# A change to a kernel

A Trainium2 kernel in raw Bass. Each change is traced through the code before it is run; then its result is given, and at the end why.

## The inputs

From the reference program:

~~~python
D_MODEL = 1024
BATCH = 1
SEQ = 1024
DEPTH = 2
D_MIX = D_MODEL
A_WIDTH = D_MIX // 2
A_GROUPS = 8
A_GDIM = A_WIDTH // A_GROUPS
CHUNK = 128
B_HEADS = 8
HEAD_DIM = (D_MIX - A_WIDTH) // B_HEADS
B_WIDTH = B_HEADS * HEAD_DIM
IDX_HEADS = 8
IDX_DIM = HEAD_DIM
TOPK_MAX = 256
Q_BLOCK = 128
ROPE_THETA = 10000.0
LN_EPS = 1e-5
ALPHA = (2.0 * DEPTH) ** 0.25
BETA = (8.0 * DEPTH) ** -0.25
SPLITS = (A_WIDTH, A_WIDTH, A_WIDTH, B_WIDTH, HEAD_DIM, HEAD_DIM, B_WIDTH,
          IDX_HEADS * IDX_DIM, IDX_DIM, IDX_HEADS)
D_IN = sum(SPLITS)
SPLIT_POINTS = tuple(int(p) for p in np.cumsum(SPLITS)[:-1])
DEPTH_2 = 1
GRID_W = 64
PLE_DIM = 256
ATT_HEADS = 8
ATT_KV_HEADS = 2
HEAD_DIM_2 = 128
DN_HEADS = 8
DN_DK = 128
DN_DV = 128
CONV_K = 5
CHUNK_2 = 64
EPS = 1e-6
ATT_W = ATT_HEADS * HEAD_DIM_2
KV_W = ATT_KV_HEADS * HEAD_DIM_2
DN_KW = DN_HEADS * DN_DK
DN_VW = DN_HEADS * DN_DV
_drawn_inputs = setup_inputs
def setup_inputs(seed=0):
    out = dict(first_inputs(seed))
    for name, value in second_inputs(seed + 1).items():
        if name != "x":
            out[name + "_2"] = value
    return out
def setup_inputs(seed=0):
    import zlib
    import numpy as np
    out = dict(_drawn_inputs(seed))
    spreads = {}
    factors = {'v_norm_g': 8.0,
     'v_norm_b': 8.0,
     'b_spatial': 8.0,
     'norm_pre_2': 2.885,
     'q_norm_2': 8.0,
     'k_norm_2': 8.0,
     'dn_norm_2': 21.26,
     'norm_post_2': 13.985,
     'ple_norm_2': 18.176}
    for name, (base, spread) in spreads.items():
        noise = np.random.default_rng([zlib.crc32(name.encode()), seed]).standard_normal(out[name].shape)
        drawn = base * np.exp(spread * noise) if base else spread * noise
        out[name] = __import__('jax').numpy.asarray(drawn.astype(out[name].dtype))
    for name, factor in factors.items():
        out[name] = (out[name] * factor).astype(out[name].dtype)
    return out
~~~

## The kernel

This version passes the check below. Parts that the changes do not touch are left out, as marked.

~~~python
from contextlib import ExitStack
import numpy as np
import concourse.bass as bass
from concourse import mybir
F32 = mybir.dt.float32
F32R = mybir.dt.float32r
I32 = mybir.dt.int32
U32 = mybir.dt.uint32
ALU = mybir.AluOpType
ACT = mybir.ActivationFunctionType
AX = mybir.AxisListType.X
P = 128
# ... lines 13 to 76 left out
class Core:
    def __init__(self, nc, t, keep):
        self.nc, self.t, self.keep, self.n = nc, t, keep, 0
        self.sems = []
        self.out_stored = [nc.alloc_semaphore(f"out_stored{i}") for i in range(3)]
# ... lines 82 to 163 left out
class FirstTile:
    def __init__(self, k, ctx, l):
# ... lines 166 to 174 left out
        (self.s_x, self.s_w, self.s_st, self.s_mv, self.s_pow, self.s_rstd, self.s_xn, self.s_xT, self.s_hf) = (
# ... lines 176 to 184 left out
    def stats(self, dve):
        dve.wait_ge(self.s_x, 16)
        for i in range(2):
            dve.bn_stats(self.st[:, i, :], self.x[:, i * HALF:(i + 1) * HALF]).then_inc(self.s_st, 1)
        dve.wait_ge(self.s_st, 2)
# ... lines 190 to 211 left out
class InputsAhead:
    def __init__(self, k, ctx):
# ... lines 214 to 221 left out
        (self.s_np, self.s_sx, self.s_pow, self.s_rx, self.s_xn, self.s_xT, self.s_hf, self.s_hi, self.s_lo, self.s_st,
# ... lines 223 to 279 left out
    def store_h(self, sp):
        sp.wait_ge(self.s_hf, 1)
        sp.dma_start(self.k.t["hTd"][:, :, 0:P], self.hf[:, :].rearrange("p (c q) -> p c q", q=P)).then_inc(self.s_st, 16)
# ... lines 283 to 293 left out
        whole = k.sb(ctx, "whole", [P, 2, NT, HD // 2], I32)
# ... lines 295 to 571 left out
def stage_select(k, l, h, block):
# ... lines 573 to 584 left out
    with ExitStack() as ctx:
        ring = h.qs[:, :, :].rearrange("p r (x n) -> p r x n", x=2)
        RING, STAGING, LEAD, TMP = HEADS, 3, 2, 4
# ... lines 588 to 609 left out
        s_st = [k.sem(f"stored{i}") for i in range(TMP)]
# ... lines 611 to 690 left out
        def _(act):
# ... lines 692 to 705 left out
            def store(u):
# ... lines 707 to 713 left out
                act.dma_start(dst, tmp[u % TMP][:, :]).then_inc(s_st[u % TMP], 16)
            def evacuate(units):
                for u in units:
                    c, m = divmod(u, NT)
                    act.wait_ge(s_mm, u + 1)
                    if u >= TMP:
                        act.wait_ge(s_st[u % TMP], 16 * (u // TMP))
# ... lines 721 to 814 left out
            for i in BLOCKS:
                keys = (i + 1) * P
                o = SC_OFF[i - FREE_BLOCKS]
                acc = h.score[:, o:o + keys]
                for hd in range(HEADS):
                    dve.wait_ge(s_relu, n + 1)
                    if hd:
                        dve.wait_ge(s_acc, n)
                        dve.scalar_tensor_tensor(acc, rbuf[n % 2][:, 0:keys], h.widx[:, i, hd:hd + 1], acc,
                                                 ALU.mult, ALU.add).then_inc(s_acc, 1)
                    else:
                        dve.tensor_scalar(acc, rbuf[n % 2][:, 0:keys], h.widx[:, i, hd:hd + 1], None,
                                          ALU.mult).then_inc(s_acc, 1)
                    n += 1
                dve.wait_ge(s_acc, n)
                link(dve.tensor_tensor(acc[:, i * P:keys], acc[:, i * P:keys], k.cst[:, C_CAUS:C_CAUS + P], ALU.add))
            spans = [h.score[:, SC_OFF[b]:SC_OFF[b + 1]] for b in range(NB)]
            sizes = [SC_OFF[b + 1] - SC_OFF[b] for b in range(NB)]
            def count(op, scalars, blocks):
                for b in blocks:
                    s1 = scalars if isinstance(scalars, float) else scalars[:, b:b + 1]
                    ins = dve.tensor_scalar(junk[:, SC_OFF[b]:SC_OFF[b + 1]], spans[b], s1, 0.0, op, ALU.add,
                                            accum_out=cnt[:, b:b + 1])
                link(ins)
            def finish(blocks):
                cols = slice(blocks[0], blocks[-1] + 1)
                thr = cur[:, :].bitcast(F32)
                link(dve.tensor_tensor(thr[:, cols], thr[:, cols], sgn[:, cols], ALU.mult))
                for b in blocks:
                    ins = dve.tensor_scalar(spans[b], spans[b], sgn[:, b:b + 1], None, ALU.mult)
                link(ins)
                count(ALU.is_gt, thr, blocks)
                link(dve.tensor_scalar(need[:, cols], cnt[:, cols], -1.0, float(TOP), ALU.mult, ALU.add))
                equal, rank = rbuf
                for b in blocks:
                    m = sizes[b]
                    link(dve.tensor_scalar(equal[:, 0:m], spans[b], thr[:, b:b + 1], None, ALU.is_equal))
                    link(dve.tensor_tensor_scan(rank[:, 0:m], equal[:, 0:m], equal[:, 0:m], 0.0, ALU.add, ALU.max))
                    link(dve.scalar_tensor_tensor(equal[:, 0:m], rank[:, 0:m], need[:, b:b + 1], equal[:, 0:m],
                                                  ALU.is_le, ALU.mult))
                    link(dve.scalar_tensor_tensor(equal[:, 0:m], spans[b], thr[:, b:b + 1], equal[:, 0:m],
                                                  ALU.is_gt, ALU.add))
                    link(dve.tensor_scalar(spans[b], equal[:, 0:m], -1.0, -NEG, ALU.add, ALU.mult))
            count(ALU.is_ge, 0.0, range(NB))
            link(dve.tensor_scalar(cnt[:, :], cnt[:, :], float(TOP), None, ALU.is_ge))
            for b in range(NB):
                other = float(sizes[b] - TOP + 1)
                ins = dve.tensor_scalar(need[:, b:b + 1], cnt[:, b:b + 1], float(TOP) - other, other, ALU.mult, ALU.add)
            link(dve.tensor_scalar(sgn[:, :], cnt[:, :], 2.0, -1.0, ALU.mult, ALU.add))
            for b in reversed(range(NB)):
                ins = dve.tensor_scalar(spans[b], spans[b], sgn[:, b:b + 1], None, ALU.mult)
            link(ins)
            both = h.score[:, SC_OFF[OWN]:SC_OFF[NB]]
            for b in range(2):
                dve.tensor_scalar(wneed[:, b:b + 1], need[:, OWN + b:OWN + b + 1], 2.0, -float(sizes[OWN + b]),
                                  ALU.mult, ALU.add)
            link(dve.tensor_scalar(low.bitcast(U32), both.bitcast(U32), 0xFFFF, None, ALU.bitwise_and))
            link(dve.tensor_tensor(key[:, :].bitcast(U32), both.bitcast(U32), low.bitcast(U32), ALU.bitwise_xor))
            dve.tensor_copy(low, low.bitcast(I32))
            dve.tensor_copy(key[:, :], key[:, :].bitcast(I32)).then_inc(s_key, 1)
            own = range(OWN)
            link(dve.memset(cur[:, :], 0))
            for bit in range(30, -1, -1):
                link(dve.tensor_scalar(cand[:, 0:OWN], cur[:, 0:OWN], 1 << bit, None, ALU.bitwise_or))
                count(ALU.is_ge, cand[:, :].bitcast(F32), own)
                link(dve.tensor_tensor(kept[:, 0:OWN], cnt[:, 0:OWN], need[:, 0:OWN], ALU.is_ge))
                link(dve.copy_predicated(cur[:, 0:OWN], kept[:, 0:OWN], cand[:, 0:OWN]))
            dve.wait_ge(s_rest, 1)
            finish(own)
            dve.wait_ge(s_found, 1)
            dve.tensor_scalar(cand[:, OWN:NB].bitcast(I32), whigh[:, :], -1.0, 32768.0, ALU.mult, ALU.add)
            link(dve.tensor_scalar(kept[:, OWN:NB].bitcast(I32), wlow[:, :], -1.0, 0.5, ALU.mult, ALU.add))
            link(dve.tensor_tensor(cur[:, OWN:NB], cand[:, OWN:NB], kept[:, OWN:NB], ALU.bitwise_or))
            finish(range(OWN, NB))
        done = Store()
        done.s_mm, done.early, done.all = s_mm, PRE_TILES, NT * len(CHUNKS)
        done.s_lo, done.slices = s_lo, PRE + SLICES
        done.s_ev, done.s_st, done.TMP = s_ev, s_st, TMP
    return done
def stage_attend(k, l, h, block, done, following):
# ... lines 895 to 901 stand in the diff
    ROWS = GH // 2 * P
    with ExitStack() as ctx:
        zb = [k.sb(ctx, f"zb{i}_{l}", [P, 4, P]) for i in range(2)]
        yb = [k.sb(ctx, f"yb{i}_{l}", [P, 4, P]) for i in range(2)]
        ya = [k.sb(ctx, f"ya{i}_{l}", [P, 4, P]) for i in range(VT)]
        free_bias = k.sb(ctx, f"free_bias_{l}", [P, FREE_BLOCKS * P])
        pm = [k.sb(ctx, f"pm{i}_{l}", [P, SEQ]) for i in range(PM)]
        pT = [k.sb(ctx, f"pT{i}_{l}", [P, NT, 2, GH // 2, P]) for i in range(2)]
        mx = k.sb(ctx, f"mx_{l}", [P, N])
        nm = k.sb(ctx, f"nm_{l}", [P, N])
        rs = k.sb(ctx, f"rs_{l}", [P, N])
        ri = k.sb(ctx, f"ri_{l}", [P, N])
        gq = [k.sb(ctx, f"gq{i}_{l}", [P, HALF]) for i in range(2)]
        sq = [k.sb(ctx, f"gsq{i}_{l}", [P, HEADS, 2, HD]) for i in range(2)]
        cosq = k.sb(ctx, f"gcos_{l}", [P, HEADS, 2, HD // 2])
        sinq = k.sb(ctx, f"gsin_{l}", [P, HEADS, 2, HD // 2])
        za = [k.sb(ctx, f"gza{i}_{l}", [P, HALF]) for i in range(2)]
        ws = k.sb(ctx, f"ws_{l}", [P, GROUPS, P])
        gv = k.sb(ctx, f"gv_{l}", [P, VT, HALF])
        wmT = k.sb(ctx, f"wmT_{l}", [P, GROUPS, P])
        bs = k.sb(ctx, f"bs_{l}", [P, GROUPS])
        vg = k.sb(ctx, f"vg_{l}", [P, 2, A_W])
        uz = k.sb(ctx, f"guz_{l}", [P, VT, HALF])
        st = k.sb(ctx, f"gst_{l}", [P, VT, 6])
        mv = k.sb(ctx, f"gmv_{l}", [P, 2, VT, 2])
        rstd = k.sb(ctx, f"grstd_{l}", [P, 2, VT])
        power = k.sb(ctx, f"gpow_{l}", [P, VT])
        s_qk, s_msk, s_nm, s_exp, s_ri, s_T, s_pT, s_pv, s_km, s_zs, s_y, s_ch = (k.sem(n) for n in (
            "scores", "masked", "neg_max", "exps", "inverse_sums", "turned", "turned_kept", "values", "mix_kept",
            "z_times_values", "y_b", "dve_chain"))
        s_in, s_hi, s_lo, s_mv, s_rstd, s_vc, s_vg, s_vn, s_uz, s_wm, s_mix, s_pow = (k.sem(n) for n in (
            "inputs", "q_hi", "q_lo", "mean_var", "rstd", "v_centred", "v_scaled", "v_normed", "u_times_z", "w_masked",
            "mixed", "power"))
        s_q = [k.sem(f"q_loaded{i}") for i in range(2)]
        s_zb = [k.sem(f"zb_loaded{i}") for i in range(2)]
        s_za = [k.sem(f"za_loaded{i}") for i in range(2)]
        s_v, s_u, s_ws = k.sem("v_loaded"), k.sem("u_loaded"), k.sem("w_spatial_loaded")
        s_bst = [k.sem(f"y_b_stored{i}") for i in range(2)]
        s_ast = [k.sem(f"y_a_stored{i}") for i in range(2)]
        def parts(p):
            return [range(a, min(a + 4, TILE[p] + 1)) for a in range(0, TILE[p] + 1, 4)]
        def q_after(n):
            return n // HEADS + 2 if n % HEADS == 6 and n // HEADS + 2 < NT else None
        def y_after(n):
            i, hd = divmod(n, HEADS)
            return VT * (i // 3 - 1) + hd - 2 if i in (4, 7) and 2 <= hd < 2 + VT else None
        def mix_after(n):
            i, hd = divmod(n, HEADS)
            return (i // 3 - 1, hd // 2) if i in (3, 6) and hd % 2 == 0 else None
        def values_after(n):
            return (n // GH - 1, n % GH - 1) if n >= GH and n % GH else None
        turn_at, extra_at = [6], []
        for n in range(N):
            extra_at.append(turn_at[n] + len(parts(n // HEADS)))
            turn_at.append(extra_at[n] + (2 if q_after(n) is not None else 0) + (1 if y_after(n) is not None else 0))
        def q_turn(m):
            return 4 * m if m < 2 else extra_at[HEADS * (m - 2) + 6]
        def y_turn(m):
            b, j = divmod(m, VT)
            return extra_at[HEADS * (4 + 3 * b) + 2 + j]
        @block.sync
        def _(sp):
            def load_q(m):
                if m >= 2:
                    sp.wait_ge(s_lo, m - 1)
                sp.dma_start(gq[m % 2][:, :], t["pj"][0, :, TILE[m], :]).then_inc(s_q[m % 2], 16)
            def load_zb(i):
                if i >= 2:
                    sp.wait_ge(s_y, 2 * (i - 1))
                cols = slice(TILE[i] * P, (TILE[i] + 1) * P)
                sp.dma_start(zb[i % 2][:, :, :], t["pj_zbT"][:, :, cols]).then_inc(s_zb[i % 2], 16)
            def load_za(m):
                if m >= 2:
                    sp.wait_ge(s_uz, m - 1)
                sp.dma_start(za[m % 2][:, :], t["pj"][2, :, m, :]).then_inc(s_za[m % 2], 16)
            def load_v(b):
                if b:
                    sp.wait_ge(s_mix, 4 * b)
                sp.dma_start(gv[:, :, :], t["pj"][1, :, VT * b:VT * (b + 1), :]).then_inc(s_v, 16)
            def load_u(b):
# ... lines 982 to 984 left out
            def store_b(i):
                sp.wait_ge(s_y, 2 * (i + 1))
                cols = slice(TILE[i] * P, (TILE[i] + 1) * P)
# ... lines 988 to 992 left out
            for i in range(done.TMP):
                sp.wait_ge(done.s_st[i], 16 * (NT // done.TMP))
# ... lines 995 to 1000 left out
            for i in range(done.TMP):
                sp.wait_ge(done.s_st[i], 16 * (done.all // done.TMP))
# ... lines 1003 to 1012 left out
            for i in range(NT):
# ... lines 1014 to 1033 left out
                if i == 6:
# ... lines 1035 to 1038 left out
                    for p in range(following.LEAD):
                        m = following.ORDER[p]
                        sp.wait_ge(s_ast[m % 2], 16 * (m // 2 + 1))
                        sp.wait_ge(s_bst[TILE.index(m) % 2], 16 * (TILE.index(m) // 2 + 1))
# ... lines 1043 to 1045 left out
        def _(pe):
            ident = k.cst[:, C_ID:C_ID + P]
            def scores(n):
                p, hd = divmod(n, HEADS)
                i = TILE[p]
# ... lines 1051 to 1099 left out
            def values(v, slot):
                i = TILE[v // 2]
# ... lines 1102 to 1134 left out
        def _(act):
            def exps(n):
                keys = (TILE[n // HEADS] + 1) * P
# ... lines 1138 to 1153 left out
            def keep_q(m):
                for q in range(2):
                    src = turned(q_turn(m) + q)
                    act.activation(h.qs[:, 4 * q:4 * q + 4, TILE[m] * P:(TILE[m] + 1) * P], src, ACT.Copy).then_inc(s_pT, 1)
# ... lines 1158 to 1208 left out
        def _(dve):
            link = chainer(dve, s_ch)
            def rope_products(m):
                dve.wait_ge(s_q[m % 2], 16 * (m // 2 + 1))
                src = gq[m % 2][:, :].rearrange("p (h a d) -> p h a d", h=HEADS, a=2)
                cos, sin = k.rope[:, 0, TILE[m]], k.rope[:, 1, TILE[m]]
# ... lines 1215 to 1225 left out
            def mask(n):
                i = TILE[n // HEADS]
# ... lines 1228 to 1235 left out
                                         mx[:, n:n + 1]).then_inc(s_msk, 1)
                dve.wait_ge(s_msk, n + 1)
                dve.tensor_scalar(nm[:, n:n + 1], mx[:, n:n + 1], -scale, None, ALU.mult).then_inc(s_nm, 1)
            def invert(v):
                dve.wait_ge(s_exp, GH * (v + 1))
                dve.reciprocal(ri[:, GH * v:GH * (v + 1)], rs[:, GH * v:GH * (v + 1)]).then_inc(s_ri, 1)
            def gate(v):
                i, x = divmod(v, 2)
                dve.wait_ge(s_pv, v + 1)
                if x == 0:
                    dve.wait_ge(s_zb[i % 2], 16 * (i // 2 + 1))
                    if i >= 2:
                        dve.wait_ge(s_bst[i % 2], 16 * (i // 2))
                dst = yb[i % 2][:, 2 * x:2 * x + 2, :]
                both = ps[:, 6, :].rearrange("p (w j q) -> p w j q", w=2, j=GH // 2)
                dve.tensor_tensor(dst, both[:, 0], zb[i % 2][:, 2 * x:2 * x + 2, :], ALU.mult).then_inc(s_zs, 1)
                dve.wait_ge(s_zs, v + 1)
                dve.tensor_tensor(dst, dst, both[:, 1], ALU.mult).then_inc(s_y, 1)
            def keep_mixed(b, j):
                dve.wait_ge(s_mix, 4 * b + j + 1)
                dve.wait_ge(s_uz, VT * (b + 1))
                for x in range(2):
                    g = 2 * j + x
                    dst = uz[:, :, g * GD:(g + 1) * GD]
                    ins = dve.scalar_tensor_tensor(dst, ps[:, 7, 256 * x:256 * (x + 1)]
                                                   .rearrange("p (c d) -> p c d", c=VT), bs[:, g:g + 1], dst,
                                                   ALU.add, ALU.mult)
                ins.then_inc(s_km, 1)
            def v_stats(b, j):
                dve.wait_ge(s_v, 16 * (b + 1))
                link(dve.bn_stats(st[:, j, :], gv[:, j, :]))
                if j == VT - 1:
                    for m in range(VT):
                        ins = dve.bn_aggr(mv[:, b, m, :], st[:, m:m + 1, :])
                    ins.then_inc(s_mv, 1)
            def centre(b, j):
                dve.wait_ge(s_rstd, b + 1)
                dve.tensor_scalar(gv[:, j, :], gv[:, j, :], mv[:, b, j, 0:1], rstd[:, b, j:j + 1],
                                  ALU.subtract, ALU.mult).then_inc(s_vc, 1)
            def times_z(b, j):
                m = VT * b + j
                dve.wait_ge(s_u, 16 * (b + 1))
                dve.wait_ge(s_za[m % 2], 16 * (m // 2 + 1))
                dve.tensor_tensor(uz[:, j, :], uz[:, j, :], za[m % 2][:, :], ALU.mult).then_inc(s_uz, 1)
            rope_products(0)
            rope_sum(0)
            rope_products(1)
            rope_sum(1)
            dve.wait_ge(done.s_mm, done.all)
            dve.memset(free_bias[:, :], 0.0)
            link(dve.engine_nop())
            link(dve.tensor_copy(free_bias[:, (FREE_BLOCKS - 1) * P:], k.cst[:, C_CAUS:C_CAUS + P]))
            for n in range(AHEAD):
                mask(n)
            dve.wait_ge(s_in, 48)
            for n in range(N):
                i, hd = divmod(n, HEADS)
                if n + AHEAD < N:
                    mask(n + AHEAD)
                if n % GH == GH - 1:
                    invert(n // GH)
                if n >= 2 * GH and n % GH == 0:
                    gate(n // GH - 2)
                if n and mix_after(n - 1) is not None:
                    keep_mixed(*mix_after(n - 1))
                if i + 2 < NT and hd == 0:
                    rope_products(i + 2)
                if i + 2 < NT and hd == 1:
                    rope_sum(i + 2)
                if i in (1, 4) and hd >= 4:
                    v_stats(i // 3, hd - 4)
                if i in (2, 5) and hd < 4:
                    centre(i // 3, hd)
                if i in (2, 5) and hd >= 4:
                    times_z(i // 3, hd - 4)
            for v in range(N // GH - 2, N // GH):
                gate(v)
        following.s_bst, following.s_ast, following.stores = s_bst, s_ast, NT // 2
        following.s_qk, following.scores, following.s_msk = s_qk, N, s_msk
        following.s_pv, following.values = s_pv, N // GH
# ... lines 1316 to 1322 stand in the diff
        self.stg = [k.nc.alloc_sbuf_tensor_at(f"ostg{i}_{l}", [P, D], F32, offset=base + self.STG_AT + 4 * D * i)
                    for i in range(self.EARLY_W)]
        self.SMALL_AT = self.STG_AT + 4 * D * self.EARLY_W
        self.yf = [k.nc.alloc_sbuf_tensor_at(f"oyf_early{i}_{l}", [P, KC, P], F32,
                                             offset=base + self.SMALL_AT + 256 + 4 * D * i) for i in range(self.LEAD)]
        self.s_wl = [k.sem(f"w_loaded{i}") for i in range(self.STAGING)]
        self.s_yl = [k.sem(f"early_y_loaded{i}") for i in range(self.LEAD)]
    def load_w(self, sp, slices):
        for kc in slices:
            sp.dma_start(self.stg[kc % self.STAGING][:, :], self.k.t["w_out"][self.l, kc * P:(kc + 1) * P, :]).then_inc(
                self.s_wl[kc % self.STAGING], 16)
    def load_y(self, sp, p):
        m = self.ORDER[p]
        sp.dma_start(self.yf[p][:, :, :], self.k.t["yTd"][:, :, m * P:(m + 1) * P]).then_inc(self.s_yl[p], 16)
def stage_first_output(k, l, x_in, x_out, first, ahead, block, begun):
    nc, t, ps = k.nc, k.t, k.ps
    with ExitStack() as ctx:
        w = k.sb(ctx, f"w_out_{l}", [P, 2, KC, D], F32R)
        STAGING, LEAD, SLOTS, ORDER = begun.STAGING, begun.LEAD, 4, begun.ORDER
        YF, YS = 2, 3 if ahead else 4
        gb = k.sb(ctx, f"ogb_{l}", [P, 2, D])
        xb = [k.sb(ctx, f"oxb0_{l}", [P, D])]
        yf = [k.sb(ctx, f"oyf{i}_{l}", [P, KC, P]) for i in range(YF)]
        ys = [k.sb(ctx, f"oys{i}_{l}", [P, 2, KC, P], F32R) for i in range(3)]
        zb = [k.sb(ctx, f"ozb{i}_{l}", [P, D]) for i in range(3)]
        xb.append(k.sb(ctx, f"oxb1_{l}", [P, D]))
        begun.stg.append(k.sb(ctx, f"ostg3_{l}", [P, D]))
        stg = begun.stg
        k.sb(ctx, f"opad_{l}", [P, (begun.base + begun.STG_AT - nc.sbuf_base) // 4])
        k.sb(ctx, f"oheld_{l}", [P, begun.EARLY_W * D])
        s_wl = begun.s_wl
        if ahead:
            ahead.lend(stg)
        s_yl = [k.sem(f"y_loaded{i}") for i in range(YF)]
        s_whi, s_wlo, s_yhi, s_ylo = (k.sem(n) for n in ("w_hi", "w_lo", "y_hi", "y_lo"))
        st = k.sb(ctx, f"ost_{l}", [P, 2, 6])
        mv = k.sb(ctx, f"omv_{l}", [P, NT, 2])
        rstd = k.sb(ctx, f"orstd_{l}", [P, NT])
        power = k.sb(ctx, f"opow_{l}", [P, 1])
        assert nc.sbuf_base <= begun.base + begun.SMALL_AT + 256
        if YS > 3:
            k.sb(ctx, f"oheld_small_{l}", [P, (begun.base + begun.SMALL_AT + 256 - nc.sbuf_base) // 4])
            ys.append(k.sb(ctx, f"oys3_{l}", [P, 2, KC, P], F32R))
        s_gb, s_mm, s_g, s_mv, s_rstd, s_pow, s_o, s_ch = (k.sem(n) for n in (
            "gb_loaded", "projected", "gated", "mean_var", "rstd", "pool_chain", "done",
            "dve_chain"))
        s_x = [k.sem(f"x_loaded{i}") for i in range(2)]
        s_st = [k.sem(f"x_stored{i}") for i in range(3)]
        @block.sync
        def _(sp):
            def load_y(n):
                if n >= LEAD + YF:
                    sp.wait_ge(s_ylo, n - YF + 1)
                m = ORDER[n]
                sp.dma_start(yf[n % YF][:, :, :], t["yTd"][:, :, m * P:(m + 1) * P]).then_inc(s_yl[n % YF], 16)
            sp.wait_ge(begun.s_pv, begun.values)
            for kc in range(begun.EARLY_W, KC):
                if kc >= STAGING:
                    sp.wait_ge(s_wlo, kc - STAGING + 1)
                begun.load_w(sp, (kc,))
                if kc == STAGING:
                    for i in range(2):
                        sp.wait_ge(begun.s_bst[i], 16 * begun.stores)
                        sp.wait_ge(begun.s_ast[i], 16 * begun.stores)
                    load_y(LEAD)
                    load_y(LEAD + 1)
            sp.dma_start(gb[:, 0, :], t["ln_g"][l:l + 1, :].to_broadcast([P, D])).then_inc(s_gb, 16)
            sp.dma_start(gb[:, 1, :], t["ln_b"][l:l + 1, :].to_broadcast([P, D])).then_inc(s_gb, 16)
# ... lines 1391 to 1396 stand in the diff
                    sp.wait_ge(s_mv, n)
                if 1 < n < NT - LEAD:
                    load_y(n + LEAD)
                if n + 1 < NT:
                    load_x(n + 1)
                if ahead and n == NT:
                    ahead.store_h(sp)
                if n:
                    sp.wait_ge(s_o, n)
                    m = ORDER[n - 1]
                    sp.dma_start(x_out[m * P:(m + 1) * P, :], zb[(n - 1) % 3][:, :]).then_inc(s_st[(n - 1) % 3], 16)
# ... lines 1408 to 1424 stand in the diff
                    ahead.load_w(sp, 2 * n - 5)
            for i in range(3):
                sp.wait_ge(s_st[i], 16 * len(range(i, NT, 3)))
            if ahead:
                sp.wait_ge(ahead.s_st, 16)
        @block.tensor
        def _(pe):
            def part(n, kc):
                for x, (a, b) in enumerate(((0, 0), (0, 1), (1, 0))):
                    for half in range(2):
                        mm = pe.matmul(ps[:, 2 * (n % SLOTS) + half, :], ys[n % YS][:, a, kc, :],
                                       w[:, b, kc, half * HALF:(half + 1) * HALF],
                                       start=(kc == 0 and x == 0), stop=(kc == KC - 1 and x == 2))
                if kc == KC - 1:
                    mm.then_inc(s_mm, 1)
            pe.wait_ge(begun.s_msk, begun.scores)
            pe.wait_ge(begun.s_pT, begun.turns)
            pe.wait_ge(begun.s_y, begun.values)
            for kc in range(KC):
                pe.wait_ge(s_wlo, kc + 1)
                for n in range(LEAD):
                    if kc == 0:
                        pe.wait_ge(s_ylo, n + 1)
                    part(n, kc)
            for n in range(LEAD, NT):
                pe.wait_ge(s_ylo, n + 1)
                if n >= SLOTS:
                    pe.wait_ge(s_g, n - SLOTS + 1)
                for kc in range(KC):
                    part(n, kc)
            if first:
                pe.wait_ge(s_g, NT - SLOTS + 1)
                first.turn(pe)
            if ahead:
                pe.wait_ge(s_g, NT - SLOTS + 1)
                ahead.turn(pe)
        @block.scalar
        def _(act):
            def y_hi(n):
                if n < LEAD:
                    act.wait_ge(begun.s_yl[n], 16)
                else:
                    act.wait_ge(s_yl[n % YF], 16 * (len(range(LEAD + (n - LEAD) % YF, n + 1, YF))))
                if n == 1:
                    act.wait_ge(begun.s_pv, begun.values)
                if n == LEAD:
                    act.wait_ge(s_ylo, LEAD)
                if n >= YS:
                    act.wait_ge(s_mm, n - YS + 1)
                act.activation(ys[n % YS][:, 0], (begun.yf[n] if n < LEAD else yf[n % YF])[:, :, :], ACT.Copy).then_inc(s_yhi, 1)
            act.wait_ge(begun.s_qk, begun.scores)
            for kc in range(KC):
                if kc < LEAD:
                    y_hi(kc)
                act.wait_ge(s_wl[kc % STAGING], 16 * (kc // STAGING + 1))
                act.activation(w[:, 0, kc, :], stg[kc % STAGING][:, :], ACT.Copy).then_inc(s_whi, 1)
            for n in range(LEAD, NT):
                y_hi(n)
                if ahead and n == NT - 2:
                    for v in range(4):
                        ahead.w_hi(act, v)
            if first:
                first.modulate(act)
            if ahead:
                ahead.square(act, 0)
                ahead.square(act, 1)
                for v in range(4, KC):
                    ahead.w_hi(act, v)
                ahead.scale(act)
        @block.gpsimd
        def _(pool):
            pool.memset(power[:, :], -0.5).then_inc(s_pow, 1)
            def y_lo(n):
                pool.wait_ge(s_yhi, n + 1)
                pool.tensor_tensor(ys[n % YS][:, 1], (begun.yf[n] if n < LEAD else yf[n % YF])[:, :, :],
                                   ys[n % YS][:, 0].bitcast(F32), ALU.subtract).then_inc(s_ylo, 1)
            for n in range(LEAD):
                y_lo(n)
            for n in range(NT):
                if n + LEAD < NT:
# ... lines 1505 to 1517 left out
        def _(dve):
# ... lines 1519 to 1523 left out
            for n in range(NT + 1):
# ... lines 1525 to 1530 left out
                if n < NT:
                    z = zb[n % 3]
                    if n >= 3:
                        dve.wait_ge(s_st[n % 3], 16 * (n // 3))
# ... lines 1535 to 1554 left out
def stage_attention_inputs(k, a, ahead):
# ... lines 1556 to 1563 left out
    with ExitStack() as ctx:
# ... lines 1565 to 1590 left out
        s_st = [k.sem(f"h_stored{i}") for i in range(2)]
        block = ctx.enter_context(nc.Block())
        def unit(n, c):
            return UNITS.index((n, c))
# ... lines 1595 to 1599 left out
        def _(sp):
# ... lines 1601 to 1612 left out
            def store_h(n):
                sp.wait_ge(s_hf, n)
                sp.dma_start(t["hTd"][:, :, n * P:(n + 1) * P], hf[n % 2][:, :, :]).then_inc(s_st[n % 2], 16)
# ... lines 1616 to 1632 left out
            for i in range(2):
                sp.wait_ge(s_st[i], 16 * len(range(1, NT)[(i + 1) % 2::2]))
# ... lines 1635 to 1705 left out
        def _(act):
# ... lines 1707 to 1712 left out
            def scale_h(n):
                act.wait_ge(s_xT, n)
                if n >= 3:
                    act.wait_ge(s_lo, n - 2)
                    act.wait_ge(s_st[n % 2], 16 * ((n - 1) // 2))
# ... lines 1718 to 2043 left out
def stage_branch(k, yT, w_branch, gate_off, silu_off, mix_out, y_in=None, mix_in=None, ahead=None, conv=None, first=None):
# ... lines 2045 to 2048 left out
    RING, STAGING, LEAD, TMP, U = 4, 3, 2, 3, 8
    SLICES = len(kinds) * KC
    DONE = 1 if first else 0
    with ExitStack() as ctx:
        hs = k.sb(ctx, f"bhs{tag}", [P, 2, KC, SEQ], F32R)
        mixT = k.sb(ctx, f"bmix{tag}", [P, KC, SEQ])
        ring = k.sb(ctx, f"bring{tag}", [P, RING, 2, HALF], F32R)
# ... lines 2056 to 2062 left out
        s_used, s_mm, s_act, s_sm, s_in, s_mul, s_add, s_st = (k.sem(n) for n in (
# ... lines 2064 to 2075 left out
        def _(sp):
# ... lines 2077 to 2110 left out
            for f in range(KC):
                sp.wait_ge(s_add, 2 * f + 2)
                sp.dma_start(mix_out[:, f, kept:], mixT[:, f, kept:]).then_inc(s_st, 16)
            sp.wait_ge(s_st, 16 * KC)
# ... lines 2115 to 2381 left out
        last = Store()
# ... lines 2383 to 2850 left out
        last.column, last.s_mm, last.s_raw, last.s_cv, last.s_T, last.s_vk = C - 1, s_mm, s_raw, s_cv, s_T, s_vk
# ... lines 2852 to 2869 left out
        S = pair("dstate", HG, D2)
# ... lines 2871 to 3487 left out
def stage_mix_out(k, x3, wg, kept):
    nc, t, ps = k.nc, k.t, k.ps
    THREE = ((0, 0), (0, 1), (1, 0))
    LEAD, SLOTS, STAGING, SLICES = kept.TILES, 4, 3, 2 * KC
# ... lines 3492 to 3631 left out
def stage_ple(k, x3, wg):
# ... lines 3633 to 3635 left out
    with ExitStack() as ctx:
# ... lines 3637 to 3651 left out
        s_st = k.out_stored
# ... lines 3653 to 3656 left out
        def _(sp):
# ... lines 3658 to 3660 left out
            for n in range(NT):
                sp.wait_ge(s_o, n + 1)
                sp.dma_start(t["out"][0, n * P:(n + 1) * P, :], m[n % 3][:, :]).then_inc(s_st[n % 3], 16)
            for i in range(3):
                sp.wait_ge(s_st[i], 16 * len(range(i, NT, 3)))
# ... lines 3666 to 3746 left out
        def _(dve):
# ... lines 3748 to 3762 left out
            for n in range(NT + 1):
                if n < NT:
                    dve.wait_ge(s_sg, n + 1)
                    dve.wait_ge(s_e, n + 1)
                    if n >= 3:
                        dve.wait_ge(s_st[n % 3], 16 * (n // 3))
# ... lines 3769 to 3898 left out
~~~

## The check

Each version is built for the chip and then run in the instruction-level simulator with its race detector on. The run must end, and the outputs must be finite and agree with the reference within bounds. A version can fail by a data race, a semaphore race, a deadlock, NaN or inf, wrong values, a read of memory that it has not written, or a refusal by the build. The simulator fills memory that was never written with NaN and refuses most reads of bytes that still belong to an earlier tile. The race detector takes semaphore waits and drains, with what follows from them, as order. Queue order serves between TensorE's matmuls and transposes, except in the row-tile case below; on another engine it does not order a compute instruction's write after an earlier compute instruction's read, whatever the distance. It also counts as data races, when nothing orders them, two engines on one PSUM bank and 32-partition quadrant, reads included; two matmuls from different row tiles of one tiling mode into one bank and quadrant; and two Pool instructions in which different Q7 cores both read or both write the same 16 partitions, the cores being counted from each operand's start partition. A wait on an engine's compute instruction covers its earlier compute instructions. Most reads of SBUF or PSUM bytes last written under another tensor's name are refused, padding included.

## Change 1, to the kernel above

~~~diff
--- before.py
+++ after.py
@@ -895,7 +895,7 @@
     nc, t, ps = k.nc, k.t, k.ps
     N = NT * HEADS
     PM, AHEAD, GH = 5, 4, 4
-    TILE = (1, 2, 3, 4, 5, 6, 7, 0)
+    TILE = (0, 1, 2, 3, 4, 5, 6, 7)
     VT = NT // 2
     scale = float(HD ** -0.5)
     VALUE_SLOTS = 3
@@ -1316,7 +1316,7 @@
         following.s_y, following.s_pT, following.turns = s_y, s_pT, turn_at[N]
 class OutputAhead:
     LEAD, EARLY_W, STAGING = 3, 3, 4
-    ORDER = (1, 2, 3, 0, 4, 5, 6, 7)
+    ORDER = (0, 1, 2, 3, 4, 5, 6, 7)
     STG_AT = 4 * (HEADS * SEQ + 2 * SEQ + NT * 2 * HD + NT * HEADS + SC_OFF[-1]) + 4 * (17408 + 512)
     def __init__(self, k, l, base):
         self.k, self.l, self.base = k, l, base
@@ -1391,6 +1391,9 @@
             def load_x(n):
                 m = ORDER[n]
                 sp.dma_start(xb[n % 2][:, :], x_in[m * P:(m + 1) * P, :]).then_inc(s_x[n % 2], 16)
+            def wait_stored(tile):
+                p = ORDER.index(tile)
+                sp.wait_ge(s_st[p % 3], 16 * (p // 3 + 1))
             load_x(0)
             for n in range(NT + 1):
                 if n:
@@ -1408,17 +1411,17 @@
                 if first and n == 3:
                     first.load_w(sp)
                 if first and n == 5:
-                    sp.wait_ge(s_st[0], 32)
+                    wait_stored(0)
                     first.load_x(sp, x_out)
                 if ahead and n == 3:
-                    sp.wait_ge(s_st[0], 16)
+                    wait_stored(1)
                     sp.wait_ge(s_wlo, KC)
                     ahead.load_x(sp, 1)
                     ahead.load_npre(sp)
                     for v in range(4):
                         ahead.load_w(sp, v)
                 if ahead and n == 5:
-                    sp.wait_ge(s_st[0], 32)
+                    wait_stored(0)
                     ahead.load_x(sp, 0)
                 if ahead and n in (5, 6):
                     ahead.load_w(sp, 2 * n - 6)
~~~

### Trace

1. Hunks in order.
 - `TILE` goes from (1,2,3,4,5,6,7,0) to the identity. It selects the tile at each attention position: `gq` source, `h.qs` columns, rope columns, `parts`, mask width, `pj_zbT` and `yTd` columns.
 - `OutputAhead.ORDER` goes from (1,2,3,0,4,5,6,7) to the identity. It selects `yTd`, `x_in` and `x_out` tiles per output position.
 - A helper `wait_stored(tile)` is added on SP over `s_st[p % 3]`.
 - `first`, n == 5: `s_st[0]` >= 32 becomes `wait_stored(0)`.
 - `ahead`, n == 3: `s_st[0]` >= 16 becomes `wait_stored(1)`.
 - `ahead`, n == 5: `s_st[0]` >= 32 becomes `wait_stored(0)`.

2. Turn numbering under the new `TILE`. `parts(p)` gives one part for positions 0 to 3 (tiles 0 to 3) and two for 4 to 7. Position 0 was tile 1, also one part. Position 3 was tile 4 with two parts and is now tile 3 with one; position 7 was tile 0 with one and is now tile 7 with two. `turn_at` starts at 6, so after position 0 it is 6 + 8 + 2 (the q turn at n = 6) = 16. `q_turn`, `y_turn` and `following.turns = turn_at[N]` all come from the same lists. The final total is unchanged, since the multiset of tiles is unchanged. The visible numbering holds no literal tied to the old order.

3. Is q ready in time and in the right place? `load_q(m)` reads `t["pj"][0, :, TILE[m], :]`, `rope_products(m)` uses `k.rope[:, 0, TILE[m]]`, and `keep_q(m)` writes columns `TILE[m]*P`. All three move together. `scores(n)` takes `i = TILE[p]`. The q for position 2 is turned at n = 6, while position 2 starts at n = 16 and masks run four ahead. For position 7 the turn is at n = 46 against n = 56. These distances belong to positions, not tiles.

4. `h.qs` is also the select ring. `ring` splits every row into two halves of 512 columns. Old `keep_q(0)` wrote columns 128 to 255 of all eight rows; the new one writes 0 to 127, the same rows and the same half x = 0. Any protection by slot or by half covers both. The exact ACT wait stands in left-out lines.

5. Masks. Tiles 0 and 1 use the free case, tiles 2 to 7 the `h.score` spans. `free_bias` is 256 wide: zeroed, then its last 128 columns get the causal block through `link`. That setup precedes `for n in range(AHEAD): mask(n)`, so tile 0 at position 0 finds it written. The scores for tile 2 are now first needed at n = 16 instead of n = 8, later rather than earlier. The slice expression inside `mask` is left out, but it takes `i` from `TILE`, and both free tiles already exist in the passing order.

6. Do `values` and `gate` tolerate tile 0 first? `values(v, slot)` uses `TILE[v // 2]`. Previously v = 14 with tile 0 already went through `values_after` slots 0 to 2, so a one-chunk group is not new in that path; v = 0 and 1 now take it. The last v = 15 now has eight chunks in the tail. The splitting lines are left out. `gate(0)` comes at n = 8, waits `s_pv` >= 1 and `s_zb[0]` >= 16, and writes `yb[0]`. `gate(4)` (position 2) waits `s_bst[0]` >= 16. The count of `s_y` stays two per position.

7. z and y DRAM columns. `load_zb(i)` and `store_b(i)` both use `TILE[i]`, so z columns meet the matching values. For the early y loads, m = 0, 1, 2. The waits are `s_ast[0]` 16, `s_ast[1]` 16, `s_ast[0]` 32, and with `TILE.index(m)` = 0, 1, 2, `s_bst[0]` 16, `s_bst[1]` 16, `s_bst[0]` 32. Could store 2 fill the 16 meant for store 0? `gate` waits `s_bst[i % 2]` >= 16*(i // 2) before rewriting `yb`, so store 2 follows store 0. The y_a tiles 0 to 3 are turned at position 4, before the i == 6 block. No load waits for a later position.

8. Could the early buffers now land on live bytes? In words after the h region, zb, yb, ya, free_bias, pm and pT come to 1024+1024+2048+256+5120+8192 = 17664, plus 256 for mx to ri, 17920 = 17408+512. So the early `stg` covers gq and sq, and early `yf` covers cosq, sinq, za, ws and the start of gv. Uses of these are tied to positions (rope ends at position 5, `times_z` at 5, mixing at 6), not tile numbers. The guard lines at i == 6 are partly left out, but nothing in them needs to grow.

9. The tail now has tile 7, so `h.score` and full-width `pm` are live to the end. h is 8192+2048+1024+64+4224 = 15552 words; `w[:, 0]` covers exactly the 8192 words of `h.qs`, and ACT first waits `begun.s_qk` >= 64. `w[:, 1]` reaches `h.score`; its writer is left out, though s_wlo output follows data whose W loads start early. If that writer is DVE, it comes after `gate(15)`, which waits `s_pv` >= 16, and those values follow all exps and masks.
 - `ys[0]` lies at words 21504 to 23552, over pm1 to pm3, which n = 61, 62, 63 use. `y_hi(0)` has no `s_pv` wait. ACT has however to evacuate the last turns into `pT` before it, and each such copy needs the PE turn finished; every visible `s_pT` increment is on ACT. The PE reads of full-width pm are therefore complete.
 - `ys[1]` reaches into pT and `if n == 1` waits for all values.
 - New `yf[0]` covers free_bias and pm0; SP has waited `begun.s_pv`, `s_bst` and `s_ast` in full.

10. PSUM handover. PE waits `begun.s_msk` >= 64, `begun.s_pT` >= turns and `begun.s_y` >= 16 before the first `part`. The Trainium skill asks for PSUM to be guarded by bank and quadrant, and these totals cover every score, turn and value bank whichever tile is last.

11. Output order. `load_y(3)` and `load_y(4)` go after all stores; n = 2, 3, 4 load 5, 6, 7. `load_x` and the store of position n - 1 use the same `ORDER`, so residual, y and destination agree: position 0 is tile 0, position 3 tile 3, position 7 tile 7.

12. `wait_stored`. Tile 1 has p = 1: `s_st[1]` >= 16, its store issued at n = 2, before the n == 3 wait, so no hang. Tile 0 has p = 0: `s_st[0]` >= 16, its store issued at n = 1. By n == 5 position 3 has also been issued on `s_st[0]`. The Trainium skill warns that two DMAs in flight on one semaphore can fill each other's count. Here DVE at n = 3 does `dve.wait_ge(s_st[n % 3], 16 * (n // 3))`, that is 16, before rewriting `zb[0]`, and SP stores position 3 after `s_o` >= 4. The increments are serial, so 16 means tile 0 landed.

13. Did the lost 32 also protect SBUF? It only meant that `zb[0]` had been stored at position 3, and DVE waits `s_st[0]` >= 32 itself before it rewrites `zb[0]` at position 6, so that buffer does not depend on the SP wait. `stg` reuse is guarded by the retained `s_wlo` >= KC. Final waits for all three `s_st` remain.

14. Weighing. The riskiest new access is the read of `x_out` tile 0 after only 16 on `s_st[0]`, closed by the DVE wait before `zb[0]` is rewritten. Second is the full-width last tile under early `ys[0]`, closed by ACT's own turn evacuations. Remaining doubt sits in left-out lines that might name a tile literally. The forecast is a pass.

Verdict before the run: it passes the check (chance of passing: 88 in 100).

### Result

The version passed the check. It also gave the right result on a Trainium2 chip.

## Why change 1 passed

A near version failed with a data race:

~~~text
RaceCondition: Single-core race (core 0)
READ(x2) without proper synchronization with prior op WRITE(x2) that updates x_stored1_525 to 16, but this READ only waited on x_stored1_525 >= 0 since its last clear or decrement (8 increments before that are not counted). Both are SDMA packets (numbered per (queue, engine) ring, over the whole run, in the order their producers registered them): prior is packets on HWDGE queue of SP (qSPDynamicHW) engines 0,1,2,3,4,5,6,7,8,9,10,11,12,13,14,15 (#317 on engine 0); current is packets on HWDGE queue of SP (qSPDynamicHW) engines 0,1,2,3,4,5,6,7,8,9,10,11,12,13,14,15 (#321 on engine 0): same ring ( [cut]
[cut]
~~~

From that version to this one:

~~~diff
--- before.py
+++ after.py
@@ -1392,4 +1392,7 @@
                 m = ORDER[n]
                 sp.dma_start(xb[n % 2][:, :], x_in[m * P:(m + 1) * P, :]).then_inc(s_x[n % 2], 16)
+            def wait_stored(tile):
+                p = ORDER.index(tile)
+                sp.wait_ge(s_st[p % 3], 16 * (p // 3 + 1))
             load_x(0)
             for n in range(NT + 1):
@@ -1409,8 +1412,8 @@
                     first.load_w(sp)
                 if first and n == 5:
-                    sp.wait_ge(s_st[0], 32)
+                    wait_stored(0)
                     first.load_x(sp, x_out)
                 if ahead and n == 3:
-                    sp.wait_ge(s_st[0], 16)
+                    wait_stored(1)
                     sp.wait_ge(s_wlo, KC)
                     ahead.load_x(sp, 1)
@@ -1419,5 +1422,5 @@
                         ahead.load_w(sp, v)
                 if ahead and n == 5:
-                    sp.wait_ge(s_st[0], 32)
+                    wait_stored(0)
                     ahead.load_x(sp, 0)
                 if ahead and n in (5, 6):
~~~

The fragile place is the reload from `x_out` that SP starts while later tiles are still being stored. Under the old `ORDER` tile 1 stood at position 0 and tile 0 at position 3, so `sp.wait_ge(s_st[0], 16)` and `sp.wait_ge(s_st[0], 32)` named exactly their stores.

With the identity order tile 1 is position 1, stored on `s_st[1]`. `wait_stored(1)` gives p = 1 and waits `s_st[1]` >= 16 before `ahead.load_x(sp, 1)`. The near version has the new order but keeps `s_st[0]` >= 16 there. Its message names a WRITE(x2) that takes `x_stored1` to 16 and a READ(x2) that waited on it only to >= 0; position 1 is the first store on that semaphore, so the read is `ahead.load_x(sp, 1)`. The numbers #317 and #321 fit, with `load_y(6)`, `load_x(4)` and the store of position 2 issued between the two.

The deciding rule is the skill's: two DMAs are unordered even on one queue, and the completion semaphore gives the order.

For tile 0 the old 32 was already more than enough. `wait_stored(0)` lowers it to `s_st[0]` >= 16. That is exact, because DVE waits `s_st[n % 3]` >= 16 at n = 3 before it rewrites `zb[0]`, and SP stores position 3 only after `s_o` >= 4, so the two stores on this semaphore cannot overlap. The message matches tile 1's lines only.

The trace in hindsight. The forecast was right. Step 12 decided it: tile 1 at p = 1, its store issued at n = 2, the wait `s_st[1]` >= 16 at n == 3, and the serial increments on `s_st[0]` for tile 0. The final weighing put tile 0's lowered count first, while the near run shows that tile 1's change of semaphore was the part that had to be made. Steps 4, 5, 6, 8 and 9 leaned on left-out lines: the ACT wait before `keep_q`, the slice in `mask`, the splitting in `values`, the guard at i == 6 and the writer of `w[:, 1]`. The pass in the simulator and the right result on the chip leave no sign of a fault in them; the lines themselves remain unseen.

To carry over. When a change permutes the order in which tiles are stored through rotating semaphores, recompute for each later DRAM reload of a named tile both which semaphore its store increments and the count that store brings.
